# A change to a kernel

A Trainium2 kernel in Tile. Each change is traced through the code before it is run; then its result is given, and at the end why.

## The inputs

From the reference program:

~~~python
D_MODEL = 1024
BATCH = 1
SEQ = 512
DEPTH = 1
CHUNK = 64
D_MIX = D_MODEL
D_RWKV = D_MIX // 2
D_CONV = D_MIX - D_RWKV
HEAD_SIZE = 64
N_HEADS = D_RWKV // HEAD_SIZE
LORA_W = 64
LORA_A = 64
LORA_G = 128
CONV_WIDTH = 31
D_FF = 2816
D_SHIFT = 3 * D_RWKV + LORA_W + LORA_A + LORA_G
D_IN = D_SHIFT + 2 * D_CONV
RMS_EPS = 1e-6
GN_EPS = 64e-5
LN_EPS = 1e-5
DECAY_SCALE = math.exp(-0.5)
kernel_name = "hybrid_rwkv7_conformer_conv_macaron_block"
_first_inputs = setup_inputs
_narrow_inputs = setup_inputs
~~~

The reference program's inputs, by name, type and shape:

~~~text
x: float32 [1, 512, 1024]
ffn1_norm_pre: float32 [1, 1024]
ffn1_norm_post: float32 [1, 1024]
ffn1_w_gu: float32 [1, 1024, 5632]
ffn1_w_down: float32 [1, 2816, 1024]
mix_norm_pre: float32 [1, 1024]
mix_norm_post: float32 [1, 1024]
w_in: float32 [1, 1024, 2816]
shift_mu: float32 [1, 1792]
w_up: float32 [1, 64, 512]
w0: float32 [1, 512]
a_up: float32 [1, 64, 512]
a0: float32 [1, 512]
g_up: float32 [1, 128, 512]
k_k: float32 [1, 512]
k_a: float32 [1, 512]
r_k: float32 [1, 8, 64]
gn_w: float32 [1, 512]
gn_b: float32 [1, 512]
conv_dw: float32 [1, 31, 512]
conv_b: float32 [1, 512]
conv_ln_w: float32 [1, 512]
conv_ln_b: float32 [1, 512]
w_out: float32 [1, 1024, 1024]
ffn2_norm_pre: float32 [1, 1024]
ffn2_norm_post: float32 [1, 1024]
ffn2_w_gu: float32 [1, 1024, 5632]
ffn2_w_down: float32 [1, 2816, 1024]
~~~

## The kernel

This version passes the check below.

~~~python
import math
from contextlib import ExitStack, contextmanager
import concourse.bass as bass
from concourse import mybir
from concourse.masks import make_identity
from concourse._compat import with_exitstack
F32 = mybir.dt.float32
F32R = mybir.dt.float32r
I32 = mybir.dt.int32
BF16 = mybir.dt.bfloat16
AF = mybir.ActivationFunctionType
ALU = mybir.AluOpType
AX = mybir.AxisListType
PSUM = bass.MemoryType.PSUM
DRAM = bass.MemoryType.DRAM
P = 128
D = 1024
SEQ = 512
NT = SEQ // P
KD = D // P
DFF = 2816
NF = DFF // P
RMS_EPS = 1e-6
class Ctx:
    pass
def rsqrt_small(c, v, tag, scale=1.0):
    nc = c.nc
    n = v.shape[-1]
    p = v.shape[0]
    y = c.sm.tile([P, n], F32, name="rs_y", tag=f"rsy{n}", bufs=4)[:p]
    w = c.sm.tile([P, n], F32, name="rs_w", tag=f"rsw{n}", bufs=4)[:p]
    nc.vector.tensor_scalar(y.bitcast(I32), v.bitcast(I32), -0.5, float(0x5F3759DF), ALU.mult, ALU.add)
    for i in range(3):
        if n == 1:
            nc.vector.scalar_tensor_tensor(w, y, v, y, ALU.mult, ALU.mult)
        else:
            nc.vector.tensor_tensor(w, y, y, ALU.mult)
            nc.vector.tensor_tensor(w, w, v, ALU.mult)
        s = scale if i == 2 else 1.0
        nc.vector.tensor_scalar(w, w, -0.5 * s, 1.5 * s, ALU.mult, ALU.add)
        nc.vector.tensor_tensor(y, y, w, ALU.mult)
    return y
def wblock(c, i, hi=None, lo=None):
    nc = c.nc
    raw = c.wp.tile([P, 1024], F32, name="wraw", tag="raw", bufs=c.nraw)
    nc.sync.dma_start(raw, c.A["w"][i])
    if hi is None:
        hi = c.wp.tile([P, 1024], F32R, name="whi", tag="hi", bufs=c.nhl)
        lo = c.wp.tile([P, 1024], F32R, name="wlo", tag="lo", bufs=c.nhl)
    nc.scalar.copy(hi, raw)
    nc.vector.tensor_tensor(lo, raw, hi, ALU.subtract)
    return hi, lo
PS_BUFS = {"A": 3, "B": 2, "C": 3}
def psum(c, shape, tag, name="ps"):
    return c.pp.tile(shape, F32, name=name, tag=tag, bufs=PS_BUFS[tag])
def mm3(nc, out, lh, ll, rh, rl, start, stop):
    nc.tensor.matmul(out, lhsT=lh, rhs=rh, start=start, stop=False)
    nc.tensor.matmul(out, lhsT=ll, rhs=rh, start=False, stop=False)
    nc.tensor.matmul(out, lhsT=lh, rhs=rl, start=False, stop=stop)
def row_ms(c, parts, n, eps):
    nc = c.nc
    s = c.sm.tile([P, len(parts)], F32, name="ms_s", tag=f"mss{len(parts)}", bufs=4)
    for i, a in enumerate(parts):
        j = c.sm.tile([P, 1024], BF16, name="ms_j", tag="msj", bufs=1)
        nc.scalar.activation(j[:, : a.shape[-1]], a, AF.Square, accum_out=s[:, i : i + 1])
    v = c.sm.tile([P, 1], F32, name="ms_v", tag="msv", bufs=4)
    if len(parts) == 2:
        nc.vector.tensor_tensor(v, s[:, 0:1], s[:, 1:2], ALU.add)
        nc.vector.tensor_scalar(v, v, 1.0 / n, eps, ALU.mult, ALU.add)
    else:
        nc.vector.tensor_scalar(v, s, 1.0 / n, eps, ALU.mult, ALU.add)
    return v
def pre_norm(c, t, x, gpre, ht, tag="B"):
    nc = c.nc
    v = row_ms(c, [x], D, RMS_EPS)
    y = rsqrt_small(c, v, "pre")
    xn = c.gp.tile([P, D], F32, name="xn", tag="g", bufs=NF)
    nc.gpsimd.tensor_tensor(xn, x, gpre, ALU.mult)
    nc.vector.tensor_scalar(xn, xn, y, None, ALU.mult)
    for h in range(2):
        pt = psum(c, [P, 4, P], tag)
        for k in range(4):
            kk = h * 4 + k
            nc.tensor.transpose(out=pt[:, k], in_=xn[:, kk * P : (kk + 1) * P], identity=c.ident)
        hi = ht[:, 0, h * 4 : h * 4 + 4, t * P : (t + 1) * P]
        lo = ht[:, 1, h * 4 : h * 4 + 4, t * P : (t + 1) * P]
        nc.scalar.copy(hi, pt)
        nc.vector.tensor_tensor(lo, pt, hi, ALU.subtract)
def post_norm(c, t, ps, gpost, scale, xin, xout):
    nc = c.nc
    v = row_ms(c, ps, D, RMS_EPS)
    fg = c.gp.tile([P, D], F32, name="fg", tag="g", bufs=NF)
    for h in range(2):
        nc.vector.tensor_tensor(fg[:, h * 512 : h * 512 + 512], ps[h], gpost[:, h * 512 : h * 512 + 512], ALU.mult)
    y = rsqrt_small(c, v, "post", scale)
    nc.vector.scalar_tensor_tensor(xout, fg, y, xin, ALU.mult, ALU.add)
def gain(c, i):
    g = c.qp.tile([P, D], F32, name="gain", tag="q4")
    c.nc.scalar.dma_start(g, c.A["gains"][i : i + 1, :].broadcast_to([P, D]))
    return g
def ffn(c, wbase, ht, finish):
    nc = c.nc
    gp = c.gp
    if True:
        gs = []
        def tail(f, psg, psu):
            sg = gp.tile([P, 512], F32, name="sg", tag="sg", bufs=2)
            nc.scalar.activation(sg, psg, AF.Silu)
            nc.vector.tensor_tensor(sg, sg, psu, ALU.mult)
            g = gp.tile([P, 2, 512], F32R, name="g", tag="g", bufs=NF)
            nc.scalar.copy(g[:, 0], sg)
            nc.vector.tensor_tensor(g[:, 1], sg, g[:, 0], ALU.subtract)
            gs.append(g)
        LA = 2
        pend = []
        def load(f):
            pend.append((wblock(c, wbase + 2 * f), wblock(c, wbase + 2 * f + 1)))
        for f in range(1):
            load(f)
        for f in range(NF):
            if f + 1 < NF:
                load(f + 1)
            w = pend[f]
            pss = [psum(c, [P, 512], "A") for _ in range(2)]
            spans = [(0, 512)] if f >= 2 else [(0, 256), (256, 512)]
            for a, b in spans:
                for j in range(2):
                    wh, wl = w[j]
                    for k in range(KD):
                        mm3(nc, pss[j][:, a:b], wh[:, k * P : k * P + P], wl[:, k * P : k * P + P],
                            ht[:, 0, k, a:b], ht[:, 1, k, a:b], k == 0, k == KD - 1)
            tail(f, *pss)
        wd = wbase + 2 * NF
        acc = [[None] * NT, [None] * NT]
        NS = 8
        for half in range(2):
            for t in range(NT):
                acc[half][t] = psum(c, [P, 512], ("BCCC", "BAAA")[half][t])
            nb = NF // 2 if half == 0 else (NF - NS) // 2
            for kb in range(nb):
                wh, wl = wblock(c, wd + half * (NF // 2) + kb)
                for kk in range(2):
                    k = kb * 2 + kk
                    for t in range(NT):
                        mm3(nc, acc[half][t], gs[k][:, 0, t * P : t * P + P], gs[k][:, 1, t * P : t * P + P],
                            wh[:, kk * 512 : kk * 512 + 512], wl[:, kk * 512 : kk * 512 + 512],
                            k == 0, k == NF - 1)
        last = []
        for kb in range((NF - NS) // 2, NF // 2):
            hi = gp.tile([P, 1024], F32R, name="lhi", tag="g", bufs=NF)
            lo = gp.tile([P, 1024], F32R, name="llo", tag="g", bufs=NF)
            last.append(wblock(c, wd + NF // 2 + kb, hi, lo))
        for t in range(NT):
            for kb in range(NS // 2):
                wh, wl = last[kb]
                for kk in range(2):
                    k = NF - NS + kb * 2 + kk
                    mm3(nc, acc[1][t], gs[k][:, 0, t * P : t * P + P], gs[k][:, 1, t * P : t * P + P],
                        wh[:, kk * 512 : kk * 512 + 512], wl[:, kk * 512 : kk * 512 + 512],
                        False, k == NF - 1)
            finish(t, [acc[0][t], acc[1][t]])
def shift(c, ps, mu, omu, dst):
    nc = c.nc
    nc.scalar.mul(dst, ps, omu)
    nc.vector.scalar_tensor_tensor(dst[:, 1:], ps[:, : SEQ - 1], mu, dst[:, 1:], ALU.mult, ALU.add)
class Mixer:
    HALF_SCALE = 0.5 * math.exp(-0.5)
    def __init__(self, c, ht, wbase, pool):
        self.c, self.ht, self.wbase, self.mp = c, ht, wbase, pool
        self.nblk = 0
        self.setup()
    def t(self, shape, name, bufs=1, tag=None, dt=F32):
        return self.mp.tile(shape, dt, name=name, tag=tag or name, bufs=bufs)
    def ps(self, shape, tag):
        return psum(self.c, shape, tag)
    @contextmanager
    def later(self, n):
        tc = self.c.tc
        p = tc.cur_priority
        tc.cur_priority = p + n
        yield
        tc.cur_priority = p + 1
    @contextmanager
    def at(self, p):
        tc = self.c.tc
        q = tc.cur_priority
        tc.cur_priority = p
        yield
        tc.cur_priority = q
    def setup(self):
        c, nc = self.c, self.c.nc
        V = self.t([P, 178], "vecs")
        nc.sync.dma_start(V, c.A["vecs"])
        self.V = V
        names = ["mu_r", "mu_k", "mu_v", "w0", "a0", "k_k", "k_a", "r_k", "gn_w", "gn_b", "conv_b", "ln_w", "ln_b"]
        self.v = {n: V[:, 4 * i : 4 * i + 4] for i, n in enumerate(names)}
        self.v["mu_wa"], self.v["mu_g"] = V[:, 52:53], V[:, 53:54]
        X = self.t([P, 160], "vecx")
        dw = V[:, 54:178]
        self.dw = X[:, 36:160]
        nc.vector.tensor_scalar(self.dw, dw, 0.5, None, ALU.mult)
        v = self.v
        nc.vector.tensor_scalar(X[:, 0:12], V[:, 0:12], -1.0, 1.0, ALU.mult, ALU.add)
        nc.vector.tensor_scalar(X[:, 12:14], V[:, 52:54], -1.0, 1.0, ALU.mult, ALU.add)
        v["o_r"], v["o_k"], v["o_v"], v["o_wa"], v["o_g"] = X[:, 0:4], X[:, 4:8], X[:, 8:12], X[:, 12:13], X[:, 13:14]
        nc.vector.tensor_scalar(X[:, 16:32], V[:, 12:28], 0.5, None, ALU.mult)
        v["w0h"], v["a0h"], v["kkh"], v["kah"] = X[:, 16:20], X[:, 20:24], X[:, 24:28], X[:, 28:32]
        nc.vector.tensor_scalar(X[:, 32:36], X[:, 28:32], -1.0, 1.0, ALU.mult, ALU.add)
        v["ka1"] = X[:, 32:36]
        self.wup = self.t([P, 512], "wup")
        nc.sync.dma_start(self.wup, c.A["wa_up"])
        self.gup = self.t([P, 512], "gup")
        nc.sync.dma_start(self.gup, c.A["g_up"])
        bo = self.t([P, P], "blkones")
        nc.gpsimd.memset(bo, 0.0)
        nc.gpsimd.memset(bo[0:64, 0:64], 1.0)
        nc.gpsimd.memset(bo[64:128, 64:128], 1.0)
        self.bo = bo
        self.ind = bo[:, 0:128:64]
        I2 = self.t([P, 64], "I2")
        nc.vector.tensor_copy(I2[0:64], c.ident[0:64, 0:64])
        nc.vector.tensor_copy(I2[64:128], c.ident[64:128, 64:128])
        self.I2 = I2
        self.cen = self.t([P, 64], "cen")
        nc.vector.tensor_scalar(self.cen, I2, -1.0 / 64, None, ALU.add)
        self.maskI = self.t([P, 64], "maskI")
        self.maskS = self.t([P, 64], "maskS")
        nc.gpsimd.memset(self.maskS, 0.0)
        nc.vector.tensor_tensor_scan(self.maskI, self.maskS, I2, 0.0, ALU.add, ALU.add)
        nc.vector.tensor_tensor(self.maskS, self.maskI, I2, ALU.subtract)
        self.sm = self.t([P, 8, 65], "scanmask", dt=BF16)
        nc.gpsimd.memset(self.sm, 1.0)
        nc.gpsimd.memset(self.sm[:, :, 0:1], 0.0)
        self.mdram = [c.dp.tile([64, 32, 32], F32, name="md") for _ in range(2)]
        self.rdram = [c.dp.tile([64, 32, 32], F32, name="rd") for _ in range(2)]
        self.tdram = [c.dp.tile([64, 32, 32], F32, name="td") for _ in range(2)]
        self.ndram = [c.dp.tile([64, 32], F32, name="nd") for _ in range(2)]
        self.ZR = [self.t([P, 2, 8, 3, 64], "ZR", 2) for _ in range(2)]
        self.L3A, self.L3B, self.SV, self.Rt, self.Mt = ([None, None] for _ in range(5))
        self.LC = [self.t([P, 2, 8], "LC", 2) for _ in range(2)]
        self.BV = [None] * 4
        self.T1 = [None] * 2
        self.bk = [None] * 4
        self.acc = [None] * 4
    def proj(self, split=False):
        c, nc, ht = self.c, self.c.nc, self.ht
        wh, wl = wblock(c, self.wbase + self.nblk)
        self.nblk += 1
        ps = self.ps([P, SEQ], "A")
        for a, b in [(0, 256), (256, 512)] if split else [(0, 512)]:
            for k in range(KD):
                mm3(nc, ps[:, a:b], wh[:, k * P : k * P + P], wl[:, k * P : k * P + P],
                    ht[:, 0, k, a:b], ht[:, 1, k, a:b], k == 0, k == KD - 1)
        return ps
    def conv(self, ct, split, vec):
        c, nc, v = self.c, self.c.nc, self.v
        pv = self.proj(split)
        pg = self.proj(split)
        th = self.t([P, SEQ], "cpr", 2)
        nc.scalar.activation(th, pg, AF.Tanh, scale=0.5)
        gp = self.t([P, SEQ + 30], "gpad", 2)
        nc.gpsimd.memset(gp[:, 0:30], 0.0)
        nc.vector.scalar_tensor_tensor(gp[:, 30:], th, 1.0, pv, ALU.add, ALU.mult)
        acc = self.t([P, SEQ], "cacc", 4)
        self.acc[ct] = acc
        dw = self.dw[:, ct * 31 : ct * 31 + 31]
        with self.later(c.conv_later):
            if vec:
                nc.vector.tensor_scalar(acc, gp[:, 0:SEQ], dw[:, 0:1], v["conv_b"][:, ct : ct + 1], ALU.mult, ALU.add)
                for j in range(1, 31):
                    nc.vector.scalar_tensor_tensor(acc, gp[:, j : j + SEQ], dw[:, j : j + 1], acc, ALU.mult, ALU.add)
            else:
                nc.scalar.activation(acc, gp[:, 0:SEQ], AF.Identity, scale=dw[:, 0:1], bias=v["conv_b"][:, ct : ct + 1])
                for j in range(1, 31):
                    pr = self.t([P, SEQ], "cpr", 2)
                    nc.scalar.mul(pr, gp[:, j : j + SEQ], dw[:, j : j + 1])
                    nc.gpsimd.tensor_tensor(acc, acc, pr, ALU.add)
    def lora_in(self):
        c, nc, v = self.c, self.c.nc, self.v
        ps = self.proj()
        self.wa = self.t([P, SEQ], "wa")
        shift(c, ps, v["mu_wa"], v["o_wa"], self.wa)
        nc.scalar.activation(self.wa[0:64], self.wa[0:64], AF.Tanh)
    def lora_g(self):
        c, nc, v = self.c, self.c.nc, self.v
        ps = self.proj()
        self.sg = self.t([P, SEQ], "wa")
        shift(c, ps, v["mu_g"], v["o_g"], self.sg)
        nc.scalar.activation(self.sg, self.sg, AF.Tanh, scale=0.5)
        nc.vector.tensor_scalar(self.sg, self.sg, 0.5, 0.5, ALU.mult, ALU.add)
    def prep(self, hp):
        c, nc, v = self.c, self.c.nc, self.v
        G, l = hp // 2, hp % 2
        h1 = slice(hp, hp + 1)
        ch = lambda a: a.rearrange("p (c i) -> p c i", c=8)
        if l == 0:
            self.SV[G] = self.t([P, 2, 2, 8, 64], "SV", c.ng)
        ZR, SV = self.ZR[G], self.SV[G]
        psk = self.proj()
        k = self.t([P, SEQ], "k")
        shift(c, psk, v["mu_k"][:, h1], v["o_k"][:, h1], k)
        pw = self.ps([P, SEQ], "B")
        nc.tensor.matmul(pw, lhsT=self.wup[0:64, hp * P : hp * P + P], rhs=self.wa[0:64], start=True, stop=True)
        pa = self.ps([P, SEQ], "B")
        nc.tensor.matmul(pa, lhsT=self.wup[64:128, hp * P : hp * P + P], rhs=self.wa[64:128], start=True, stop=True)
        u = self.t([P, 8, 65], "u")
        nc.gpsimd.memset(u[:, :, 0:1], 0.0)
        nc.scalar.activation(u[:, :, 1:], ch(pw), AF.Tanh, scale=0.5, bias=v["w0h"][:, h1])
        nc.vector.tensor_scalar(u[:, :, 1:], u[:, :, 1:], 1.0, None, ALU.add)
        fl = lambda a: a.rearrange("p c i -> p (c i)")
        L = u
        nc.vector.tensor_tensor_scan(fl(L), fl(self.sm), fl(u), 0.0, ALU.mult, ALU.add)
        lam = self.t([P, 8, 65], "lam")
        nc.scalar.activation(lam, L, AF.Exp, scale=-self.HALF_SCALE)
        nc.scalar.activation(L[:, :, 1:], L[:, :, 1:], AF.Exp, scale=self.HALF_SCALE)
        iL = L[:, :, 1:]
        nc.gpsimd.tensor_copy(self.LC[G][:, l], lam[:, :, 64])
        ta = self.t([P, SEQ], "ta")
        nc.scalar.activation(ta, pa, AF.Tanh, scale=0.5, bias=v["a0h"][:, h1])
        kka = self.t([P, SEQ], "tk", 2)
        nc.vector.scalar_tensor_tensor(kka, ta, 1.0, k, ALU.add, ALU.mult)
        bk = self.t([P, 8, 3, 64], "bk", c.nbk)
        self.bk[hp] = bk
        for r, s in ((slice(0, 64), 0), (slice(64, 128), 2)):
            nc.vector.scalar_tensor_tensor(bk[r, :, s, :], ch(kka)[r], v["kkh"][r, h1], iL[r], ALU.mult, ALU.mult)
        nc.scalar.activation(ta, ta, AF.Identity, scale=v["kah"][:, h1], bias=v["ka1"][:, h1])
        nc.vector.tensor_tensor(ta, ta, k, ALU.mult)
        nc.vector.tensor_tensor(bk[:, :, 1, :], ch(ta), iL, ALU.mult)
        for r, s in ((slice(0, 64), 0), (slice(64, 128), 2)):
            nc.vector.scalar_tensor_tensor(ZR[r, l, :, s, :], ch(k)[r], v["k_k"][r, h1], lam[r, :, 0:64], ALU.mult, ALU.mult)
        sq = self.t([P, SEQ], "tk", 2)
        nc.scalar.activation(sq, k, AF.Square, scale=v["k_k"][:, h1])
        pn = self.ps([2, SEQ], "B")
        nc.tensor.matmul(pn, lhsT=self.ind, rhs=sq, start=True, stop=True)
        n2 = sq[0:2]
        nc.scalar.copy(n2, pn)
        nc.sync.dma_start(self.ndram[G][l * 32 : l * 32 + 32, :].rearrange("(h s) i -> h s i", h=2),
                          n2.rearrange("h (s i) -> h s i", i=32))
        psr = self.proj()
        r_ = self.t([P, SEQ], "tk", 2)
        shift(c, psr, v["mu_r"][:, h1], v["o_r"][:, h1], r_)
        nc.vector.tensor_tensor(ZR[:, l, :, 1, :], ch(r_), lam[:, :, 1:], ALU.mult)
        nc.vector.scalar_tensor_tensor(r_, r_, v["r_k"][:, h1], ta, ALU.mult, ALU.mult)
        psv = self.proj()
        vt = self.t([P, SEQ], "v", 4)
        self.BV[hp] = vt
        shift(c, psv, v["mu_v"][:, h1], v["o_v"][:, h1], vt)
        self.scores(hp)
        pv = self.ps([P, 8, 64], "B")
        for cc in range(8):
            s = slice(cc * 64, cc * 64 + 64)
            nc.tensor.matmul(pv[64:128, cc], lhsT=vt[0:64, s], rhs=self.cen[0:64], start=True, stop=True)
            nc.tensor.matmul(pv[0:64, cc], lhsT=vt[64:128, s], rhs=self.cen[64:128], start=True, stop=True)
        nc.scalar.copy(SV[64:128, l, 0], pv[64:128])
        nc.scalar.copy(SV[0:64, l, 1], pv[0:64])
        pb = self.ps([P, SEQ], "B")
        nc.tensor.matmul(pb, lhsT=self.bo, rhs=r_, start=True, stop=True)
        nc.vector.tensor_tensor(vt, vt, pb, ALU.mult)
    def scores(self, hp):
        c, nc = self.c, self.c.nc
        G, l = hp // 2, hp % 2
        if l == 0:
            self.L3A[G] = self.t([P, 2, 2, 8, 64], "L3A", c.ng)
            self.L3B[G] = self.t([P, 2, 2, 8, 64], "L3B", c.ng)
            self.Mt[G] = self.t([P, 2, 8, 64], "Mt", c.ng)
        ZR, bk, L3A, L3B, Mt = self.ZR[G], self.bk[hp], self.L3A[G], self.L3B[G], self.Mt[G]
        lo, hi = slice(0, 64), slice(64, 128)
        bc = lambda m: m.unsqueeze(1).broadcast_to([m.shape[0], 4, 64])
        for par in range(2):
            g, o = (lo, hi) if par == 0 else (hi, lo)
            s2 = slice(par, par + 2)
            za = slice(0, 64) if par == 0 else slice(64, 128)
            ra = slice(64, 128) if par == 0 else slice(0, 64)
            for c0 in (0, 4):
                ps = self.ps([P, 4, P], "B")
                for cc in range(4):
                    nc.tensor.matmul(ps[:, cc], lhsT=bk[g, c0 + cc, s2].rearrange("p a b -> p (a b)"),
                                     rhs=ZR[g, l, c0 + cc, s2].rearrange("p a b -> p (a b)"), start=True, stop=True)
                cs = slice(c0, c0 + 4)
                nc.scalar.copy(Mt[g, l, cs], ps[g, :, za])
                nc.vector.tensor_tensor(L3A[:, l, par, cs], ps[:, :, ra], bc(self.maskI), ALU.mult)
                nc.vector.tensor_tensor(ZR[o, l, cs, 2 * par, :], ps[o, :, za], bc(self.maskS[o]), ALU.mult)
            pt = self.ps([P, 8, 64], "B")
            for cc in range(8):
                nc.tensor.transpose(out=pt[:, cc], in_=bk[g, cc, s2].rearrange("p a b -> p (a b)"),
                                    identity=c.ident[g, g])
            nc.scalar.copy(L3B[:, l, par], pt)
    def solve(self, G):
        c, nc = self.c, self.c.nc
        Mt = self.Mt[G]
        md = self.mdram[G].rearrange("(l g c f) j i -> l g c f j i", l=2, g=2, c=8)
        for par in range(2):
            for f in range(2):
                r0 = par * 64 + f * 32
                for l in range(2):
                    nc.sync.dma_start(md[l, par, :, f].rearrange("c j i -> j c i"), Mt[r0 : r0 + 32, l, :, f * 32 : f * 32 + 32])
        N = self.t([P, 32, 32], "N")
        D = self.t([P, 3, 32], "D")
        hs = (slice(0, 64), slice(64, 128))
        for h in hs:
            nc.sync.dma_start(N[h], self.mdram[G])
            nc.sync.dma_start(D[h, 0], self.ndram[G])
        nc.vector.tensor_scalar(D[:, 0], D[:, 0], 1e-12, None, ALU.max)
        nc.vector.reciprocal(D[:, 1], D[:, 0])
        T = self.t([P, 32, 16], "T")
        nc.gpsimd.memset(T, 0.0)
        for e, h in enumerate(hs):
            nc.vector.tensor_scalar(D[h, 2, 0:16], D[h, 1, e::2], -1.0, None, ALU.mult)
            nc.gpsimd.memset(T[h].rearrange("p i q -> p (i q)")[:, 16 * e :: 33], 1.0)
        nc.gpsimd.tensor_tensor(N, N, D[:, 1:2, :].broadcast_to([P, 32, 32]), ALU.mult)
        tmp = self.t([P, 256], "stmp")
        for j in range(31):
            m, n = 31 - j, j // 2 + 1
            w = tmp[:, : m * n].rearrange("p (a b) -> p a b", b=n)
            nc.gpsimd.tensor_tensor(w, N[:, j, j + 1 :].unsqueeze(2).broadcast_to([P, m, n]),
                                    T[:, j : j + 1, :n].broadcast_to([P, m, n]), ALU.mult)
            nc.gpsimd.tensor_tensor(T[:, j + 1 :, :n], T[:, j + 1 :, :n], w, ALU.subtract)
        W = N.rearrange("p i k -> p (i k)")[:, 0:512].rearrange("p (q i) -> p q i", i=32)
        nc.gpsimd.tensor_tensor(W, T.rearrange("p i q -> p q i"), D[:, 2, 0:16].unsqueeze(2).broadcast_to([P, 16, 32]), ALU.mult)
        nc.gpsimd.tensor_tensor(T, T, D[:, 2:3, 0:16].broadcast_to([P, 32, 16]), ALU.mult)
        for e, h in enumerate(hs):
            nc.sync.dma_start(self.rdram[G].rearrange("s (q e) i -> s e q i", e=2)[:, e], W[h])
            nc.sync.dma_start(self.tdram[G].rearrange("s i (e q) -> s i e q", e=2)[:, :, e], T[h])
        Rt = Mt
        self.Rt[G] = Rt
        T1 = self.t([P, 2, 8, 32], "T1", tag="N")
        rd = self.rdram[G].rearrange("(l g c f) j i -> l g c f j i", l=2, g=2, c=8)
        td = self.tdram[G].rearrange("(l g c f) j i -> l g c f j i", l=2, g=2, c=8)
        for par in range(2):
            nc.gpsimd.memset(Rt[par * 64 + 32 : par * 64 + 64, :, :, 0:32], 0.0)
            for l in range(2):
                nc.sync.dma_start(T1[par * 64 : par * 64 + 32, l], td[l, par, :, 0].rearrange("c j i -> j c i"))
                for f in range(2):
                    r0 = par * 64 + f * 32
                    nc.sync.dma_start(Rt[r0 : r0 + 32, l, :, f * 32 : f * 32 + 32], rd[l, par, :, f].rearrange("c j i -> j c i"))
        self.T1[G] = T1
    def solve_b(self, G):
        c, nc = self.c, self.c.nc
        Mt = Rt = self.Mt[G]
        T1 = self.T1[G]
        pP = self.ps([P, 2, 8, 32], "C")
        P1 = self.t([P, 2, 8, 32], "P1", 2, tag="cpr")
        pR = self.ps([P, 2, 8, 32], "C")
        up = [slice(0, 32), slice(64, 96)]
        dn = [slice(32, 64), slice(96, 128)]
        for l in range(2):
            for cc in range(8):
                for par in range(2):
                    nc.tensor.matmul(pP[dn[par], l, cc], lhsT=Mt[up[par], l, cc, 32:64], rhs=T1[up[par], l, cc], start=True, stop=True)
        for par in range(2):
            nc.scalar.copy(P1[dn[par]].rearrange("p l c (q e) -> p (l c) e q", e=2),
                           pP[dn[par]].rearrange("p l c (e q) -> p (l c) e q", e=2))
        for l in range(2):
            for cc in range(8):
                for par in range(2):
                    nc.tensor.matmul(pR[up[par], l, cc], lhsT=P1[dn[par], l, cc], rhs=Rt[dn[par], l, cc, 32:64], start=True, stop=True)
        for par in range(2):
            nc.scalar.copy(Rt[up[par], :, :, 32:64], pR[up[par]])
    def chain(self, G):
        c, nc = self.c, self.c.nc
        ZR, SV, L3A, L3B, Rt, LC, I2 = self.ZR[G], self.SV[G], self.L3A[G], self.L3B[G], self.Rt[G], self.LC[G], self.I2
        lo, hi = slice(0, 64), slice(64, 128)
        gr, ot = (lo, hi), (hi, lo)
        for par in range(2):
            nc.gpsimd.memset(SV[gr[par], :, par, 0, :], 0.0)
        Yb = None
        for cc in range(8):
            if cc % 4 == 0:
                Yb = self.t([P, 4, 2, 64], "Yb", 2)
            pc = self.ps([P, 3, 2, 64], "C")
            pd = self.ps([P, 2, 64], "C")
            lp = [(l, par) for l in range(2) for par in range(2)]
            for l, par in lp:
                nc.tensor.matmul(pc[gr[par], 2, l], lhsT=I2[gr[par]], rhs=SV[gr[par], l, par, cc],
                                 start=l == 0, stop=False, skip_group_check=True)
            for l, par in lp:
                nc.tensor.matmul(pc[gr[par], 0, l], lhsT=ZR[:, l, cc, 2 * par], rhs=SV[:, l, par, cc],
                                 start=False, stop=True, skip_group_check=True)
            Xs = self.t([P, 2, 64], "Xs", 2)
            nc.scalar.copy(Xs, pc[:, 0])
            for l, par in lp:
                nc.tensor.matmul(pd[ot[par], l], lhsT=ZR[gr[par], l, cc, 1], rhs=SV[gr[par], l, par, cc],
                                 start=l == 0, stop=False, skip_group_check=True)
            for l, par in lp:
                nc.tensor.matmul(pc[gr[par], 1, l], lhsT=Rt[gr[par], l, cc], rhs=Xs[gr[par], l],
                                 start=False, stop=True, skip_group_check=True)
            nc.scalar.copy(SV[lo, :, 0, cc], pc[lo, 1])
            nc.vector.tensor_copy(SV[hi, :, 1, cc], pc[hi, 1])
            for l, par in lp:
                nc.tensor.matmul(pc[gr[par], 2, l], lhsT=L3B[:, l, par, cc], rhs=SV[:, l, par, cc],
                                 start=False, stop=True, skip_group_check=True)
            for l, par in lp:
                nc.tensor.matmul(pd[ot[par], l], lhsT=L3A[:, l, par, cc], rhs=SV[:, l, par, cc],
                                 start=False, stop=True, skip_group_check=True)
            if cc < 7:
                for par in range(2):
                    nc.vector.tensor_tensor(SV[gr[par], :, par, cc + 1], pc[gr[par], 2],
                                            LC[gr[par], :, cc].unsqueeze(2).broadcast_to([64, 2, 64]), ALU.mult)
            nc.scalar.copy(Yb[:, cc % 4], pd)
            if cc % 4 == 3:
                self.head_out(G, cc // 4, Yb)
    def head_out(self, G, q, Yb):
        c, nc, v = self.c, self.c.nc, self.v
        lo, hi = slice(0, 64), slice(64, 128)
        gr, ot = (lo, hi), (hi, lo)
        y2 = self.ps([P, 8, 64], "B")
        yv = Yb.rearrange("p c l n -> p (c l) n")
        nc.scalar.activation(y2, yv, AF.Square)
        s = c.sm.tile([P, 8], F32, name="gs", tag="gs", bufs=2)
        nc.vector.tensor_reduce(s, y2, AX.X, ALU.add)
        nc.vector.tensor_scalar(s, s, 1.0 / 64, 64e-5, ALU.mult, ALU.add)
        y = rsqrt_small(c, s, "gn")
        nc.vector.tensor_tensor(yv, yv, y.unsqueeze(2).broadcast_to([P, 8, 64]), ALU.mult)
        ts = slice(q * 256, q * 256 + 256)
        for l in range(2):
            hp = G * 2 + l
            pz = self.ps([P, 2, 256], "B")
            for cc in range(4):
                for par in range(2):
                    nc.tensor.matmul(pz[gr[par], 0, cc * 64 : cc * 64 + 64], lhsT=Yb[ot[par], cc, l], rhs=self.I2[ot[par]], start=True, stop=True)
            nc.tensor.matmul(pz[:, 1], lhsT=self.gup[:, hp * P : hp * P + P], rhs=self.sg[:, ts], start=True, stop=True)
            o = self.BV[hp][:, ts]
            nc.vector.scalar_tensor_tensor(o, pz[:, 0], v["gn_w"][:, hp : hp + 1], o, ALU.mult, ALU.add)
            nc.vector.scalar_tensor_tensor(o, o, v["gn_b"][:, hp : hp + 1], pz[:, 1], ALU.add, ALU.mult)
    def mix_in(self, mix, k, src, ts):
        nc = self.c.nc
        nc.scalar.copy(mix[:, 0, k, ts], src[:, ts])
        nc.vector.tensor_tensor(mix[:, 1, k, ts], src[:, ts], mix[:, 0, k, ts], ALU.subtract)
    def conv_out(self, mix):
        c, nc, v = self.c, self.c.nc, self.v
        for tp in range(2):
            pbs = [self.ps([P, 2, 256], "A") for _ in range(2)]
            for ti in range(2):
                t = tp * 2 + ti
                pc = self.ps([P, 4, P], "B")
                for ct in range(4):
                    nc.tensor.transpose(out=pc[:, ct], in_=self.acc[ct][:, t * P : t * P + P], identity=c.ident)
                st = c.sm.tile([P, 6], F32, name="bst", tag="bst", bufs=2)
                nc.vector.bn_stats(st, pc.rearrange("p a b -> p (a b)"))
                mv = c.sm.tile([P, 2], F32, name="bmv", tag="bmv", bufs=2)
                nc.vector.bn_aggr(mv, st)
                va = c.sm.tile([P, 1], F32, name="lva", tag="lva", bufs=2)
                nc.vector.tensor_scalar(va, mv[:, 1:2], 1e-5, None, ALU.add)
                y = rsqrt_small(c, va, "ln")
                nm = c.sm.tile([P, 1], F32, name="lnm", tag="lnm", bufs=2)
                nc.vector.scalar_tensor_tensor(nm, mv[:, 0:1], -1.0, y, ALU.mult, ALU.mult)
                cn = self.t([P, 4, P], "gpad", 2)
                nc.scalar.activation(cn, pc, AF.Identity, scale=y, bias=nm)
                for ct in range(4):
                    nc.tensor.transpose(out=pbs[ct // 2][:, ct % 2, ti * P : ti * P + P], in_=cn[:, ct], identity=c.ident)
            for ct in range(4):
                ts = slice(tp * 256, tp * 256 + 256)
                o = self.acc[ct][:, ts]
                nc.scalar.activation(o, pbs[ct // 2][:, ct % 2], AF.Silu, scale=v["ln_w"][:, ct : ct + 1], bias=v["ln_b"][:, ct : ct + 1])
                self.mix_in(mix, 4 + ct, self.acc[ct], ts)
def w_step(c, acc, mix, w, kb, t, first, last):
    wh, wl = w
    for kk in range(2):
        k = kb * 2 + kk
        mm3(c.nc, acc, mix[:, 0, k, t * P : t * P + P], mix[:, 1, k, t * P : t * P + P],
            wh[:, kk * 512 : kk * 512 + 512], wl[:, kk * 512 : kk * 512 + 512],
            first and kk == 0, last and kk == 1)
W_ORDER = [2, 3, 0, 1]
def w_out_a(c, wbase, mix):
    acc = [psum(c, [P, 512], tag) for tag in "BAAA"]
    for n, kb in enumerate(W_ORDER[:3]):
        w = wblock(c, wbase + kb)
        for t in range(NT):
            w_step(c, acc[t], mix, w, kb, t, n == 0, False)
    return acc
def w_out_b(c, wbase, mix, acc0, finish):
    w = wblock(c, wbase + W_ORDER[3])
    for t in range(NT):
        w_step(c, acc0[t], mix, w, W_ORDER[3], t, False, True)
    ws = []
    for kb in W_ORDER:
        hi = c.gp.tile([P, 1024], F32R, name="lhi", tag="g", bufs=NF)
        lo = c.gp.tile([P, 1024], F32R, name="llo", tag="g", bufs=NF)
        ws.append(wblock(c, wbase + 4 + kb, hi, lo))
    for t in range(NT):
        acc = psum(c, [P, 512], "BCCC"[t])
        for n, kb in enumerate(W_ORDER):
            w_step(c, acc, mix, ws[n], kb, t, n == 0, n == 3)
        finish(t, [acc0[t], acc])
NB_FFN = 2 * NF + NF
NB_IN = 22
NB_OUT = 8
@with_exitstack
def body(es, tc, A, O, first=True, mixer=True, second=True):
    nc = tc.nc
    c = Ctx()
    c.tc, c.nc, c.A = tc, nc, A
    c.nraw, c.nhl = 2, 2
    c.conv_later = 600
    c.nbk, c.ng = 1, 2
    cp = es.enter_context(tc.tile_pool(name="const", bufs=1))
    c.sm = es.enter_context(tc.tile_pool(name="small", bufs=2))
    c.wp = es.enter_context(tc.tile_pool(name="w", bufs=3))
    hp = es.enter_context(tc.tile_pool(name="ht", bufs=1))
    c.pp = es.enter_context(tc.tile_pool(name="ps", bufs=4, space=PSUM))
    c.dp = es.enter_context(tc.tile_pool(name="dram", bufs=1, space=DRAM))
    c.ident = cp.tile([P, P], F32, name="ident")
    make_identity(nc, c.ident)
    xs = c.dp.tile([SEQ, D], F32, name="xs")
    def new_ht():
        return hp.tile([P, 2, KD, SEQ], F32R, name="hT", tag="ht")
    def phase():
        s = ExitStack()
        c.qp = s.enter_context(tc.tile_pool(name="q", bufs=6, reuse_waits="tile"))
        c.gp = s.enter_context(tc.tile_pool(name="g", bufs=1, reuse_waits="tile"))
        return s
    with phase():
        x = []
        g = gain(c, 0)
        for t in range(NT):
            xt = c.qp.tile([P, D], F32, name="x", tag="q4")
            nc.sync.dma_start(xt, A["x"][t * P : t * P + P, :])
            x.append(xt)
        ht = new_ht()
        for t in range(NT):
            pre_norm(c, t, x[t], g, ht)
        gpo, gpr = gain(c, 1), gain(c, 2)
        ht2 = []
        def fin(t, ps):
            if not ht2:
                ht2.append(new_ht())
            post_norm(c, t, ps, gpo, 0.5, x[t], x[t])
            nc.sync.dma_start(xs[t * P : t * P + P, :], x[t])
            pre_norm(c, t, x[t], gpr, ht2[0])
        ffn(c, 0, ht, fin)
    ht = ht2[0]
    with tc.tile_pool(name="mix", bufs=1, reuse_waits="tile") as mp:
        m = Mixer(c, ht, NB_FFN, mp)
        m.conv(0, True, False)
        m.conv(1, False, False)
        m.lora_in()
        m.prep(0)
        m.prep(1)
        m.solve(0)
        p0 = tc.cur_priority
        m.prep(2)
        m.prep(3)
        m.solve(1)
        p1 = tc.cur_priority
        m.lora_g()
        m.conv(2, False, True)
        m.conv(3, False, True)
        with m.at(p0):
            m.solve_b(0)
            m.chain(0)
        mix = new_ht()
        for k in range(2):
            m.mix_in(mix, k, m.BV[k], slice(0, SEQ))
        with m.at(p1):
            m.solve_b(1)
            m.chain(1)
        m.conv_out(mix)
        acc0 = w_out_a(c, NB_FFN + NB_IN, mix)
        for k in range(2, 4):
            m.mix_in(mix, k, m.BV[k], slice(0, SEQ))
    with phase():
        x2 = []
        gpo, gpr = gain(c, 3), gain(c, 4)
        ht3 = []
        def fin(t, ps):
            if not ht3:
                ht3.append(c.gp.tile([P, 2, KD, SEQ], F32R, name="hT3", tag="ht3"))
            xi = c.qp.tile([P, D], F32, name="x", tag="q4")
            nc.sync.dma_start(xi, xs[t * P : t * P + P, :])
            x2.append(xi)
            post_norm(c, t, ps, gpo, 1.0, xi, xi)
            pre_norm(c, t, xi, gpr, ht3[0])
        w_out_b(c, NB_FFN + NB_IN, mix, acc0, fin)
        gpo2 = gain(c, 5)
        def fin2(t, ps):
            post_norm(c, t, ps, gpo2, 0.5, x2[t], x2[t])
            nc.sync.dma_start(O["out"][t * P : t * P + P, :], x2[t])
        ffn(c, NB_FFN + NB_IN + NB_OUT, ht3[0], fin2)
def _blocks_cols(w, order):
    n = w.shape[1] // P
    t = w.reshape(KD, P, n, P).transpose(2, 1, 0, 3).reshape(n, P, KD * P)
    return t[order]
def _blocks_rows(w):
    k = w.shape[0]
    return w.reshape(k // 256, 2, P, 2, 512).transpose(3, 0, 2, 1, 4).reshape(k // P, P, 1024)
def host_layout(inputs):
    import numpy as np
    a = {k: np.asarray(v) for k, v in inputs.items()}
    gu = [f + s * NF for f in range(NF) for s in range(2)]
    win = [14, 18, 15, 19, 12] + [b for hp in range(4) for b in (4 + hp, hp, 8 + hp)] + [13, 16, 20, 17, 21]
    w = np.concatenate([
        _blocks_cols(a["ffn1_w_gu"][0], gu), _blocks_rows(a["ffn1_w_down"][0]),
        _blocks_cols(a["w_in"][0], win), _blocks_rows(a["w_out"][0]),
        _blocks_cols(a["ffn2_w_gu"][0], gu), _blocks_rows(a["ffn2_w_down"][0])])
    gains = np.concatenate([a[n] for n in ("ffn1_norm_pre", "ffn1_norm_post", "mix_norm_pre", "mix_norm_post",
                                           "ffn2_norm_pre", "ffn2_norm_post")])
    mu = a["shift_mu"][0]
    col = lambda v: v.reshape(4, P).T
    vecs = np.concatenate(
        [col(mu[0:512]), col(mu[512:1024]), col(mu[1024:1536])]
        + [col(a[n][0].reshape(512)) for n in ("w0", "a0", "k_k", "k_a", "r_k", "gn_w", "gn_b", "conv_b", "conv_ln_w", "conv_ln_b")]
        + [mu[1536:1664].reshape(P, 1), mu[1664:1792].reshape(P, 1)]
        + [a["conv_dw"][0].reshape(31, 4, P).transpose(2, 1, 0).reshape(P, 124)], axis=1)
    return {
        "x": np.ascontiguousarray(a["x"][0]), "w": np.ascontiguousarray(w), "gains": np.ascontiguousarray(gains),
        "vecs": np.ascontiguousarray(vecs),
        "wa_up": np.ascontiguousarray(np.concatenate([a["w_up"][0], a["a_up"][0]])),
        "g_up": np.ascontiguousarray(a["g_up"][0]),
    }
def kernel(**inputs):
    import concourse.bacc as _bacc
    import concourse.tile as _tile
    from concourse.bass_utils import run_bass_kernel_spmd as _run
    nc = _bacc.Bacc("TRN2", target_bir_lowering=False, num_devices=1)
    arrays = host_layout(inputs)
    A = {k: nc.dram_tensor(k, v.shape, mybir.dt.from_np(v.dtype), kind="ExternalInput").ap() for k, v in arrays.items()}
    O = {"out": nc.dram_tensor("out", (SEQ, D), F32, kind="ExternalOutput").ap()}
    with _tile.TileContext(nc, schedule_with_timeline_sim=True) as tc:
        body(tc, A, O)
    r = _run(nc, [arrays], core_ids=[0])
    return r.results[0]["out"].reshape(1, SEQ, D)
~~~

## The check

Each version is built for the chip and then run in the instruction-level simulator with its race detector on. The run must end, and the outputs must be finite and agree with the reference within bounds. A version can fail by a data race, a semaphore race, a deadlock, NaN or inf, wrong values, a read of memory that it has not written, or a refusal by the build. The simulator fills memory that was never written with NaN and refuses most reads of bytes that still belong to an earlier tile. Tile gives a tile its slot at its first write; tiles of one tag take their slots in the order in which the code first writes them, while other ready work may be reordered; a deadlock over slots is found when the kernel is built.

## Change 1, to the kernel above

~~~diff
--- before.py
+++ after.py
@@ -50,7 +50,7 @@
     nc.scalar.copy(hi, raw)
     nc.vector.tensor_tensor(lo, raw, hi, ALU.subtract)
     return hi, lo
-PS_BUFS = {"A": 3, "B": 2, "C": 3}
+PS_BUFS = {"A": 3, "B": 3, "C": 2}
 def psum(c, shape, tag, name="ps"):
     return c.pp.tile(shape, F32, name=name, tag=tag, bufs=PS_BUFS[tag])
 def mm3(nc, out, lh, ll, rh, rl, start, stop):
@@ -70,7 +70,7 @@
     else:
         nc.vector.tensor_scalar(v, s, 1.0 / n, eps, ALU.mult, ALU.add)
     return v
-def pre_norm(c, t, x, gpre, ht, tag="B"):
+def pre_norm(c, t, x, gpre, ht, tag="C"):
     nc = c.nc
     v = row_ms(c, [x], D, RMS_EPS)
     y = rsqrt_small(c, v, "pre")
@@ -135,7 +135,7 @@
         NS = 8
         for half in range(2):
             for t in range(NT):
-                acc[half][t] = psum(c, [P, 512], ("BCCC", "BAAA")[half][t])
+                acc[half][t] = psum(c, [P, 512], ("CBBB", "CAAA")[half][t])
             nb = NF // 2 if half == 0 else (NF - NS) // 2
             for kb in range(nb):
                 wh, wl = wblock(c, wd + half * (NF // 2) + kb)
@@ -467,8 +467,7 @@
         for cc in range(8):
             if cc % 4 == 0:
                 Yb = self.t([P, 4, 2, 64], "Yb", 2)
-            pc = self.ps([P, 3, 2, 64], "C")
-            pd = self.ps([P, 2, 64], "C")
+            pc = self.ps([P, 4, 2, 64], "C")
             lp = [(l, par) for l in range(2) for par in range(2)]
             for l, par in lp:
                 nc.tensor.matmul(pc[gr[par], 2, l], lhsT=I2[gr[par]], rhs=SV[gr[par], l, par, cc],
@@ -479,8 +478,8 @@
             Xs = self.t([P, 2, 64], "Xs", 2)
             nc.scalar.copy(Xs, pc[:, 0])
             for l, par in lp:
-                nc.tensor.matmul(pd[ot[par], l], lhsT=ZR[gr[par], l, cc, 1], rhs=SV[gr[par], l, par, cc],
-                                 start=l == 0, stop=False, skip_group_check=True)
+                nc.tensor.matmul(pc[ot[par], 3, l], lhsT=ZR[gr[par], l, cc, 1], rhs=SV[gr[par], l, par, cc],
+                                 start=False, stop=False, skip_group_check=True)
             for l, par in lp:
                 nc.tensor.matmul(pc[gr[par], 1, l], lhsT=Rt[gr[par], l, cc], rhs=Xs[gr[par], l],
                                  start=False, stop=True, skip_group_check=True)
@@ -490,13 +489,13 @@
                 nc.tensor.matmul(pc[gr[par], 2, l], lhsT=L3B[:, l, par, cc], rhs=SV[:, l, par, cc],
                                  start=False, stop=True, skip_group_check=True)
             for l, par in lp:
-                nc.tensor.matmul(pd[ot[par], l], lhsT=L3A[:, l, par, cc], rhs=SV[:, l, par, cc],
+                nc.tensor.matmul(pc[ot[par], 3, l], lhsT=L3A[:, l, par, cc], rhs=SV[:, l, par, cc],
                                  start=False, stop=True, skip_group_check=True)
             if cc < 7:
                 for par in range(2):
                     nc.vector.tensor_tensor(SV[gr[par], :, par, cc + 1], pc[gr[par], 2],
                                             LC[gr[par], :, cc].unsqueeze(2).broadcast_to([64, 2, 64]), ALU.mult)
-            nc.scalar.copy(Yb[:, cc % 4], pd)
+            nc.scalar.copy(Yb[:, cc % 4], pc[:, 3])
             if cc % 4 == 3:
                 self.head_out(G, cc // 4, Yb)
     def head_out(self, G, q, Yb):
@@ -562,7 +561,7 @@
             first and kk == 0, last and kk == 1)
 W_ORDER = [2, 3, 0, 1]
 def w_out_a(c, wbase, mix):
-    acc = [psum(c, [P, 512], tag) for tag in "BAAA"]
+    acc = [psum(c, [P, 512], tag) for tag in "CAAA"]
     for n, kb in enumerate(W_ORDER[:3]):
         w = wblock(c, wbase + kb)
         for t in range(NT):
@@ -578,7 +577,7 @@
         lo = c.gp.tile([P, 1024], F32R, name="llo", tag="g", bufs=NF)
         ws.append(wblock(c, wbase + 4 + kb, hi, lo))
     for t in range(NT):
-        acc = psum(c, [P, 512], "BCCC"[t])
+        acc = psum(c, [P, 512], "CBBB"[t])
         for n, kb in enumerate(W_ORDER):
             w_step(c, acc, mix, ws[n], kb, t, n == 0, n == 3)
         finish(t, [acc0[t], acc])
@@ -643,11 +642,11 @@
         m.solve(1)
         p1 = tc.cur_priority
         m.lora_g()
-        m.conv(2, False, True)
-        m.conv(3, False, True)
         with m.at(p0):
             m.solve_b(0)
             m.chain(0)
+        m.conv(2, False, True)
+        m.conv(3, False, True)
         mix = new_ht()
         for k in range(2):
             m.mix_in(mix, k, m.BV[k], slice(0, SEQ))
~~~

### Trace

1. The hunks, in order.
- `PS_BUFS`: B goes from 2 to 3 slots, C from 3 to 2; A stays at 3.
- `pre_norm`: the transpose tile `pt` moves from tag B to C.
- `ffn`: accumulator tags become "CBBB" and "CAAA".
- `chain`: `pd` is removed; `pc` grows from [P,3,2,64] to [P,4,2,64].
- The first `pd` group now writes `pc[ot[par], 3, l]` with `start=False`.
- The second `pd` group (L3A) and the copy into `Yb` move to `pc[:, 3]`.
- `w_out_a`: "CAAA". `w_out_b`: "CBBB".
- `body`: `conv(2)` and `conv(3)` are traced after `solve_b(0)` and `chain(0)`.

2. PSUM space. 3+3+2 = 8 banks, as before. The new `pc` is 4·2·64·4 = 2048 bytes, exactly one bank. The largest B tiles, among them [P,512], [P,4,128] and [P,8,64], are also 2048 bytes. Nothing exceeds a bank.

3. Slots in `ffn`. Can eight accumulators be live at once? C holds `acc[0][0]` and `acc[1][0]` (2 of 2). B holds `acc[0][1..3]` (3 of 3). A holds `acc[1][1..3]`, after every `pss` was released by `tail`. In the first `ffn` call `finish(0)` runs `post_norm`, whose reads of `ps[h]` release both C tiles, then `pre_norm` takes two C slots for `pt`. Trips t=1..3 take C slots freed by `nc.scalar.copy(hi, pt)` and the subtract. This is the old arrangement with B and C renamed, and each wait points to an earlier instruction. The opening `pre_norm` calls release their C tiles before the down projection begins.

4. Slots around `w_out`. `acc0[0]` takes one C slot and holds it until `finish(0)`. Does it starve `chain(1)`? First writes of a tag follow code order, so every `pc` of `chain(1)`, and `pP`, `pR` of `solve_b(1)`, get their slots before `acc0[0]`. Their release needs chain work and, for `pP` and `pR`, a `cpr` slot for `P1`, but not `acc0[0]`. `acc0[1..3]` in A come after the `pbs` tiles of `conv_out`, unchanged. In `w_out_b`, t=0 takes the second C slot; `finish(0, [acc0[0], acc])` frees both for `pt`. t=1..3 take the three B slots, free after `head_out` and `conv_out`. No cycle forms here.

5. C inside the mixer. `solve_b` has `pP` and `pR`: 2 of 2, both released by their `nc.scalar.copy`. `chain` has one `pc` per trip. Trip 0 reuses the slot of `pP`, trip 1 that of `pR`, trip 7 that of trip 5, freed by `nc.scalar.copy(Yb[:, cc % 4], pc[:, 3])`. `head_out` uses B only: `y2`, `pz`, `pz` in three slots. Two C slots suffice.

6. Written-bits in the merged bank. The Trainium skill, page "PSUM — Partial Sum Buffer", states that a first-flagged matmul clears the bits of the whole bank on the quadrants it writes, and an unflagged one overwrites where the bit is clear and adds where it is set. One trip, `lp` = (0,0),(0,1),(1,0),(1,1):
- Group 1, columns 256–383: (0,0) with `start=l == 0` clears quadrants 0–1, (0,1) clears quadrants 2–3. All bits of the bank are now clear except columns 256–319. The l=1 matmuls overwrite 320–383.
- Group 2, columns 0–127: clear, overwritten.
- New group 3, columns 384–511: (0,0) writes partitions 64–127, columns 384–447; (0,1) writes 0–63 of the same columns; l=1 covers 448–511. The bits are clear, so `start=False` overwrites.
- The Rt group, columns 128–255, overwrites. L3B adds onto columns 256–383, whose bits survive because no later `start` occurs. L3A adds onto 384–511.
A `start=True` in group 3 would have wiped the bits of the slot-2 sum; the change avoids it. The clearing repeats on every trip, so stale bits from `pP`, `pR` or trip cc−2 do not matter. All of `pc[:, 3]` is written before the copy into `Yb`.

7. Is group 3 ordered after both clearing matmuls? By bytes it is independent of group 1. It follows `nc.scalar.copy(Xs, pc[:, 0])` in the trace, and Tile serializes same-bank accesses of two engines within one tensor, so group 3 waits for that copy. The copy reads all 128 partitions written by group 2, and group 2 already depends on the clears in the same way, in program order on TensorE. The order needed for the overwrite is there.

8. Row tiles in one bank. The same page warns that different row tiles must not write one bank × quadrant at once. In group 3, (0,0) uses rows 0–63 and writes quadrants 2–3; (0,1) uses rows 64–127 and writes quadrants 0–1; l=1 repeats that pairing, so each quadrant sees one row tile within the group. The neighbour is new: the Rt group follows with `lhsT=Rt[gr[par], l, cc]`, rows 0–63 into quadrants 0–1 and rows 64–127 into quadrants 2–3, the opposite pairing. The last group 3 matmul, (1,1), writes quadrants 0–1 from rows 64–127; the next, Rt (0,0), writes quadrants 0–1 from rows 0–63, columns 128–191 of the same bank. Before, these went to the separate tiles `pd` and `pc`.

9. Does anything separate them? The Rt matmul waits for `Xs`. By step 7, group 3 waits for that same ScalarE copy, so once it completes all eight matmuls are free. No other engine touches the bank between the groups, so nothing between them adds a semaphore. Only TensorE queue order remains. The Trainium skill, page "TensorE: Matmul & The Clock Gate", states that matmuls start and end in order but that matmuls on different row tiles overlap, starting a few nanoseconds apart. In-order completion therefore does not prevent simultaneous writes, and 64 columns each is above the four at which the error is reported. Compare the passing code: group 1 keeps one row tile per quadrant, group 2, L3B and L3A span all 128 rows, and the Rt group was separated from group 1 by the wait on `Xs`. In `pd`, the full-row L3A group came after waits on the `SV` copies. So this unordered pair of disjoint row tiles is new, and it arises at G=0, cc=0.

10. The moved `conv` calls. `P1` (tag `cpr`, 2 slots) now precedes the `th` tiles of convs 2 and 3; it is released by the `pR` matmuls. `proj` is not called in `solve_b` or `chain`, so `nblk` still runs `lora_g`, conv 2, conv 3 over blocks 13, 16, 20, 17, 21. `self.sg` is written by `lora_g` before `head_out`. `mix = new_ht()` still follows both convs, whose reads release `ht`. The reorder changes priorities only.

11. Weighing. Space, slots, bit clearing and block order all close. The open fault is steps 8–9: disjoint row tiles writing one bank × quadrant with queue order alone between them, on every chain trip. Arithmetic in issue order would still be right, so wrong values rank below it, and a pass depends on the conflict going unreported. The forecast is a PSUM bank conflict in the first trip of `chain(0)`.

Verdict before the run: it fails with a data race (chance of passing: 30 in 100).

### Result

The version failed with a data race.

~~~text
PsumBankConflict: PSUM bank conflict (core 0): PE WRITE(ps_4347) and the earlier PE WRITE(ps_4347) both use PSUM bank 0, partitions 0-31, and nothing orders them: the earlier instruction is PE instruction #2531 and engine PE is only synchronized with PE instructions through #2522. PSUM collision: two Tensor Engine matmuls from different row tiles (stationary operands at SBUF partitions 64 and 0, tiling mode 64x64) write the same PSUM bank quadrant (partitions 0-63 and 0-63) without ordering. The PE array runs different row tiles of one tiling mode concurrently; on trn2 this is NRT error 1004 (PSUM_COLLISION) at 4 or more fp32 columns per matmul and silently wrong sums at 1-2 columns.
Prior Instruction I-4361 :  PE Matmult out=[dt.float32@ps_4347_set+448:[[512, 64], [1, 64]]] in=[dt.float32@SV_3179_set+132608:[[2048, 64], [1, 64]], dt.float32@ZR_2774_set+198208:[[3072, 64], [1, 64]]] start_tensor_calc=False stop_tensor_calc=False tile_size=(64, 64) tile_position=(64, 0) 
Current Instruction I-4362 :  PE Matmult out=[dt.float32@ps_4347_set+128:[[512, 64], [1, 64]]] in=[dt.float32@Xs_4356_set:[[128, 64], [1, 64]], dt.float32@Mt_3317_set:[[1024, 64], [1, 64]]] start_tensor_calc=False stop_tensor_calc=True tile_size=(64, 64) tile_position=(0, 0)  update:S[PE_49]+=10
~~~

## Trying a fix

Steps 8 and 9 found this: I-4361 is the last group 3 matmul (`ps_4347` element 448, stationary `ZR` at partition 64), I-4362 the first Rt one (element 128, `Mt` at 0). A repair must put a cross-engine wait between those groups and keep the one before group 3.

~~~diff
--- before.py
+++ after.py
@@ -477,8 +477,9 @@
                                  start=False, stop=True, skip_group_check=True)
             Xs = self.t([P, 2, 64], "Xs", 2)
-            nc.scalar.copy(Xs, pc[:, 0])
+            nc.scalar.copy(Xs[:, 0], pc[:, 0, 0])
             for l, par in lp:
                 nc.tensor.matmul(pc[ot[par], 3, l], lhsT=ZR[gr[par], l, cc, 1], rhs=SV[gr[par], l, par, cc],
                                  start=False, stop=False, skip_group_check=True)
+            nc.scalar.copy(Xs[:, 1], pc[:, 0, 1])
             for l, par in lp:
                 nc.tensor.matmul(pc[gr[par], 1, l], lhsT=Rt[gr[par], l, cc], rhs=Xs[gr[par], l],
~~~

The l=0 half of `Xs` is copied before group 3 and the l=1 half after it. Same-bank serialization makes group 3 wait for the first copy, the second copy wait for group 3, and every Rt matmul wait for the second. Both changes of row tile are then ordered. Bits, slots and the read of `SV` before its overwrite stay as they were. The remaining risk is a later fault from the moved convs that the first error hid. Chance of passing: 85 in 100.

The patched version passed the check.

The run confirms that the two copies order group 3 against both neighbours well enough for the detector, and that the values hold; it did not go to a chip. This cures the fault and keeps the merged bank and the moved convs. Change 1 already made group 3 wait for the `Xs` copy, which it did not have to do in its own tile `pd`; the patch adds that the second copy waits for group 3, and the Rt matmuls for the second copy. The sentence before the patch that a repair must put a cross-engine wait between the groups is too strong: giving group 3 its own bank again would also remove the conflict, at the price of the merge. No run tested one copy after group 3, with only the full-row group 2 between groups 1 and 3.

## Why change 1 failed

The deciding rule comes from the message and from the Trainium skill, "PSUM — Partial Sum Buffer", which agree: matmuls from different row tiles must not write one bank quadrant at once, and disjoint columns do not help. At 64 columns a chip would report error 1004 if the two overlap (not run). Before the change group 3 had its own tile `pd`, hence another bank, and the 64-row matmuls into each quadrant of `pc` came from one row tile.

The trace in hindsight. One sentence was found false, away from the fault: step 10 ends "The reorder changes priorities only". `at` restores `tc.cur_priority` on leaving, so convs 2 and 3 start from the same priority as before; what changes is the code order, and with it the first-write order of tag `cpr`, as that step itself says of `P1`. Steps 8 and 9 decided the case, and the result settles step 11's doubt about the conflict being reported. Step 7's claim that group 3 waits for the `Xs` copy rested on the builder's same-bank ordering, not on a printed line; the patched version relies on that same ordering three times (group 3 after the first copy, the second copy after group 3, and the l=0 Rt matmuls after the second copy), and its pass agrees with it. The operand offsets confirm cc=0: past partition 64 the `SV` offset leaves 132608 − 64·2048 = 1536 = 1024 + 512, which is l=1, par=1, cc=0, and the `ZR` offset leaves 198208 − 64·3072 = 1600 = 1536 + 64, again cc=0. The message does not print G, so "G=0" is likely, not confirmed.

To carry over. When a change merges two PSUM tiles into one bank, list for each pair of matmuls with no wait between them, neighbours or not, the partitions of `lhsT` and the output quadrants. Two different row tiles of one tiling mode writing one quadrant need separate banks, or a wait or an explicit drain between them, even at disjoint columns.
